# A change to a kernel

A Trainium2 kernel in raw Bass. Each change is traced through the code before it is run; then its result is given, and at the end why.

## The inputs

From the reference program:

~~~python
D_MODEL = 2048
BATCH = 1
SEQ = 256
DEPTH = 1
GRID_W = 64
WIN_R = 8
WIN_C = 16
ATTN_HEADS = 8
HEAD_DIM = 128
D_ATTN = ATTN_HEADS * HEAD_DIM
D_CONV = D_MODEL // 2
CONV_WIDTH = 31
CONV_PAD = CONV_WIDTH // 2
D_FF = -(-8 * D_MODEL // (3 * 256)) * 256
EPS = 1e-6
IN_SPLITS = [D_ATTN, D_ATTN, D_ATTN, D_CONV, D_CONV, D_MODEL, D_MODEL]
N_IN = sum(IN_SPLITS)
MIX_WIDTH = D_MODEL
DSWA_HEADS = (MIX_WIDTH // 2) // HEAD_DIM
DSWA_CONFIGS = ((128, 1), (512, 4), (2048, 16))
ROT_DIM = HEAD_DIM // 4
ROPE_THETA = 500000.0
MLA_HEADS = (MIX_WIDTH // 2) // HEAD_DIM
Q_LORA_RANK = 512
KV_LORA_RANK = 512
QK_NOPE_DIM = 128
QK_ROPE_DIM = 64
V_HEAD_DIM = 128
D_FF_2 = 4 * D_MODEL
Q_BLOCK = 128
NORM_EPS = 1e-6
NEG_INF = -1e30
A_WIDTH = DSWA_HEADS * HEAD_DIM
IN_SPLITS_2 = (A_WIDTH, 2 * A_WIDTH, 3 * A_WIDTH,
             3 * A_WIDTH + Q_LORA_RANK,
             3 * A_WIDTH + Q_LORA_RANK + KV_LORA_RANK)
_drawn_inputs = setup_inputs
def setup_inputs(seed=0):
    out = dict(first_inputs(seed))
    for name, value in second_inputs(seed + 1).items():
        if name != "x":
            out[name + "_2"] = value
    return out
def setup_inputs(seed=0):
    import zlib
    import numpy as np
    out = dict(_drawn_inputs(seed))
    spreads = {}
    factors = {'q_latent_norm_2': 5.379, 'kv_latent_norm_2': 2.881}
    for name, (base, spread) in spreads.items():
        noise = np.random.default_rng([zlib.crc32(name.encode()), seed]).standard_normal(out[name].shape)
        drawn = base * np.exp(spread * noise) if base else spread * noise
        out[name] = __import__('jax').numpy.asarray(drawn.astype(out[name].dtype))
    for name, factor in factors.items():
        out[name] = (out[name] * factor).astype(out[name].dtype)
    return out
~~~

## The kernel

This version passes the check below. Parts that the changes do not touch are left out, as marked.

~~~python
from contextlib import ExitStack
import concourse.bass as bass
from concourse import mybir
F32 = mybir.dt.float32
F32R = mybir.dt.float32r
I32 = mybir.dt.int32
ACT = mybir.ActivationFunctionType
ALU = mybir.AluOpType
AX_X = mybir.AxisListType.X
P = 128
T = 256
D = 2048
H = 8
DH = 128
D_CONV = 1024
TAPS = 31
PAD = TAPS // 2
# ... lines 18 to 23 left out
N = 512
AHEAD = 4
SCALE_A = DH ** -0.5
SCALE_B = (DH + ROPE_B) ** -0.5
STAGES = [("conv_in", 2, 16), ("qkv", 3, 16), ("gates", 4, 16), ("merge", 4, 8), ("out1", 2, 16),
          ("ff1", 11, 16), ("down1", 2, 44), ("latent", 1, 16), ("krope", 1, 1), ("aq", 1, 16),
          ("up_lat", 7, 2), ("akv", 2, 16), ("out2", 2, 16), ("up2a", 4, 16), ("down2a", 2, 32), ("up2b", 4, 16),
          ("down2b", 2, 32)]
C0 = {}
TOTAL = 0
for _name, _pairs, _per in STAGES:
    C0[_name] = TOTAL
# ... lines 36 to 42 stand in the diff
    _a += _na
    _b += _nb
_sums = [("x", 8), ("out1", 8), ("h1", 8), ("down1", 8), ("h2", 8), ("latent", 4), ("out2", 8), ("h3", 8),
         ("down2", 8)]
SUMS = {n: sum(k for _, k in _sums[:i + 1]) for i, (n, _) in enumerate(_sums)}
ORDER = [2, 3, 0, 1]
PERM = [2 * q + i for q in ORDER for i in range(2)]
G0 = {"x": 0, "z": 4, "merged": 6, "h1": 10, "f": 14, "h2": 25, "latent": 29, "h3": 31, "u0": 35, "u1": 43,
      "end": 51}
# ... lines 52 to 55 left out
GAINS = [("mix_pre_g", 16), ("ffn_pre_g", 16), ("norm_attn_pre_2", 16), ("norm_mlp_pre_2", 16),
         ("q_latent_norm_2", 4), ("kv_latent_norm_2", 4), ("conv_ln_g", 8), ("conv_ln_b", 8), ("b_dw", 8)]
GC = {}
_c = 0
for _name, _n in GAINS:
    GC[_name] = _c
    _c += _n
NGAIN = _c
TWO_PI = 6.283185307179586
PI_LO = 3.1415925
def build(nc, a, out):
    ctx = ExitStack()
    def sb(name, shape, dt=F32, c=ctx):
        return c.enter_context(nc.sbuf_tensor(name, shape, dt))
    def sem(name):
        return ctx.enter_context(nc.semaphore(name))
# ... lines 72 to 74 left out
    xh = sb("xh", [P, 16, T], F32R)
    xl = sb("xl", [P, 16, T], F32R)
    st = sb("st", [P, 2, 2, N])
    sg = sb("sg", [P, 2, N])
    ident = sb("ident", [P, P])
    ones = sb("ones", [P, P])
    gcol = sb("gcol", [P, NGAIN])
    ssq = sb("ssq", [P, 10, 2, 4])
# ... lines 83 to 86 left out
    s1 = ExitStack()
    gates = sb("gates", [P, 2, 4096], c=s1)
    qkv = sb("qkv", [P, 2, 3072], c=s1)
    cacc = sb("cacc", [P, 8, T], c=s1)
    oh = sb("oh", [P, 8, T], F32R, c=s1)
    ol = sb("ol", [P, 8, T], F32R, c=s1)
    bias = sb("bias", [P, 2, T], c=s1)
    bflip = sb("bflip", [P, 2, T], c=s1)
    qkt1 = sb("qkt1", [P, 2, T], c=s1)
    prob1 = sb("prob1", [P, 2, T], c=s1)
    pt1 = sb("pt1", [P, 2, T], c=s1)
# ... lines 98 to 103 stand in the diff
    cl = sb("cl", [P, 8, T], F32R, c=s1)
    s1b = ExitStack()
    zt = sb("zt", [P, 8, T + 2 * PAD], c=s1b)
    s1b.close()
    ch = sb("ch", [P, 8, T], F32R, c=s1)
    s1.close()
    s0 = ExitStack()
    xin = sb("xin", [P, 2, D], c=s0)
    gload = sb("gload", [P, P], c=s0)
# ... lines 113 to 116 left out
    hres = sb("hres", [P, 2, D])
    gpost = sb("gpost", [P, D])
# ... lines 119 to 145 left out
    acc = sb("acc", [P, 2, D], c=s4)
    s4.close()
    psA = ctx.enter_context(nc.psum_tensor("psA", [P, 2, N], F32))
    psB = ctx.enter_context(nc.psum_tensor("psB", [P, 2, N], F32))
    psT = ctx.enter_context(nc.psum_tensor("psT", [P, 2, N], F32))
    ps6 = ctx.enter_context(nc.psum_tensor("ps6", [P, N], F32))
    ps7 = ctx.enter_context(nc.psum_tensor("ps7", [P, N], F32))
# ... lines 153 to 155 left out
    used = sem("used")
    a_free = sem("a_free")
    b_free = sem("b_free")
    tsrc = sem("tsrc")
# ... lines 160 to 166 stand in the diff
    rp_in = sem("rp_in")
    mk_in = sem("mk_in")
    rp_out = sem("rp_out")
    bias_in = sem("bias_in")
    hres_in = sem("hres_in")
    gp_in = sem("gp_in")
    c2_in = sem("c2_in")
    zeroed = sem("zeroed")
    cols_t = sem("cols_t")
    cols_e = sem("cols_e")
    acs = sem("acs")
    var_ok = sem("var_ok")
    sq_ok = sem("sq_ok")
# ... lines 180 to 185 stand in the diff
    cv_ok = sem("cv_ok")
    cvv = sem("cvv")
    cvs = sem("cvs")
# ... lines 189 to 215 left out
    acc_ok = sem("acc_ok")
# ... lines 217 to 219 left out
    w_in, w_ao, w_co, w_out = (wview(a[n][0]) for n in ("w_in", "w_attn_o", "w_conv_o", "w_out"))
# ... lines 221 to 224 left out
    x_v = a["x"][0].rearrange("(m p) d -> p m d", p=P)
    out_v = out[0].rearrange("(m p) d -> p m d", p=P)
    block = ctx.enter_context(nc.Block())
    def flat(v):
        return v.rearrange("p a b -> p (a b)")
    def backwards(v):
        step, count = v.ap[-1]
        return bass.AP(v.tensor, v.offset + step * (count - 1), [list(d) for d in v.ap[:-1]] + [[-step, count]])
    def raw_value(b, per, it):
# ... lines 234 to 241 stand in the diff
            sp.dma_start(raw[:, b % 4, :].rearrange("p (k n) -> p k n", k=2), src).then_inc(raw_in[b % 4], 16)
        def pair(name, per, i, wa, ca, wb, cb, step, k0=0, perm=None):
            b = C0[name] - per
            for half, (w, c) in enumerate(((wa, ca), (wb, cb))):
                for k in range(per // 2):
                    load(b + half * per // 2 + k, per, i,
                         w[k0 + (perm[k] if perm else k), :, :, bass.ds(i * step + (c - step), N) if step else slice(c, c + N)])
        for j in range(2):
# ... lines 250 to 256 stand in the diff
            pair("gates", 16, i, w_in, 5120, w_in, 5120 + N, 1024)
        with sp.Fori(1, 5) as i:
            pair("merge", 8, i, w_ao, 0, w_co, 0, N)
        with sp.Fori(1, 3) as i:
            pair("out1", 16, i, w_out, 0, w_out, N, 1024)
# ... lines 262 to 266 left out
        sp.wait_ge(lo_ready, C0["krope"] - 3)
# ... lines 268 to 276 left out
        for g, (j, bank, rows) in enumerate(OUT2):
            c = 1024 * j + N * bank
            for k in range(4):
                load(C0["out2"] + 4 * g + k, 0, 0, w_out2[4 * rows + k, :, :, c:c + N])
        for half, (up, dn) in enumerate((("up2a", "down2a"), ("up2b", "down2b"))):
            with sp.Fori(1, 5) as i:
# ... lines 283 to 302 stand in the diff
        pool.dma_start(rload[0:120, 0:31], a["rpb"][0].rearrange("h r c -> (h r) c")).then_inc(rp_in, 16)
        pool.wait_ge(rp_in, 16)
        pool.wait_ge(zeroed, 1)
# ... lines 306 to 311 left out
        def head_bias(h):
            for r in range(4):
                src = bass.AP(rpb_tab.tensor, (15 * h + 7 - r) * 128, [[1, 64], [128, 4], [1, 64]])
                dst = bflip[64 * (r % 2):64 * (r % 2) + 64, r // 2, :].rearrange("p (i c) -> p i c", i=4)
                pool.dma_start(dst, src).then_inc(bias_in, 16)
            pool.wait_ge(bias_in, 64 * (h + 1))
            if h >= 1:
                pool.wait_ge(sm_ok, h)
            nc.gpsimd.tensor_tensor(bias[:].rearrange("p m (i c) -> p (m i) c", c=64),
# ... lines 321 to 327 stand in the diff
        pool.dma_start(gpost[:], a["mix_post_g"].partition_broadcast(P)).then_inc(gp_in, 16)
        pool.wait_ge(tsrc, G0["f"] - 4)
        pool.dma_start(gpost[:], a["ffn_post_g"].partition_broadcast(P)).then_inc(gp_in, 16)
        pool.wait_ge(tsrc, G0["latent"] - 4)
        pool.dma_start(gpost[:], a["norm_attn_post_2"].partition_broadcast(P)).then_inc(gp_in, 16)
# ... lines 333 to 336 left out
        def rope(x1, x2, f0, heads, r, step):
            n = heads * r
            for m in range(2):
# ... lines 340 to 347 left out
                nc.gpsimd.tensor_tensor(t[3], x1[:, m], sin, ALU.mult).then_inc(rot, 1)
                pool.wait_ge(rot, step[0] + 1)
                nc.gpsimd.tensor_tensor(x1[:, m], t[0], t[1], ALU.subtract)
                nc.gpsimd.tensor_tensor(x2[:, m], t[2], t[3], ALU.add).then_inc(rot, 1)
# ... lines 352 to 358 left out
        pool.wait_ge(a_free, A0["aq"] + 1)
        pool.wait_ge(b_free, B0["aq"] + 1)
        rope(heads_view(aqkv, 0, DH, 0, 16), heads_view(aqkv, 0, DH, 16, 16), 32, H, 16, step)
        pool.wait_ge(a_free, A0["up_lat"] + 2)
        pool.wait_ge(b_free, B0["up_lat"] + 1)
        rope(heads_view(uq, 0, 192, 128, 32), heads_view(uq, 0, 192, 160, 32), 0, H, 32, step)
        pool.wait_ge(a_free, A0["akv"] + 1)
        pool.wait_ge(b_free, B0["akv"] + 1)
        rope(heads_view(aqkv, 1024, DH, 0, 16), heads_view(aqkv, 1024, DH, 16, 16), 32, H, 16, step)
        pool.wait_ge(tsrc, G0["u0"] - 4)
        pool.dma_start(gpost[:], a["norm_mlp_post_2"].partition_broadcast(P)).then_inc(gp_in, 16)
    @block.scalar
    def _(act):
        def split(b, per=0, it=0):
            if b >= TOTAL:
                return
            act.wait_ge(raw_in[b % 4], raw_value(b, per, it))
            if b >= 4:
                act.wait_ge(used, b + per * it - 3)
            nc.scalar.activation(hi[:, b % 4, :], raw[:, b % 4, :], ACT.Copy).then_inc(hi_ready, 1)
        sums = [0]
        def square(src, dst, k):
            if sums[0] >= 2:
                act.wait_ge(acs, sums[0] - 1)
            nc.scalar.activation(dst, src, ACT.Square, accum_out=k).then_inc(acs, 1)
            sums[0] += 1
        def group_hi(g, dst, gain=None, when=None):
            act.wait_ge(tdone, g + 1 if when is None else when)
            if gain is None:
                nc.scalar.activation(flat(dst), flat(psT[:]), ACT.Copy).then_inc(thi, 1)
                return
            for j in range(4):
                ins = nc.scalar.activation(dst[:, j, :], psT[:, j // 2, T * (j % 2):T * (j % 2) + T], ACT.Copy,
                                           scale=gcol[:, gain + j:gain + j + 1])
            ins.then_inc(thi, 1)
        roots = [0]
        def root(k):
            act.wait_ge(var_ok, roots[0] + 1)
            nc.scalar.activation(stat[:, k, 1, :], stat[:, k, 0, :], ACT.Sqrt).then_inc(sq_ok, 1)
# ... lines 398 to 412 stand in the diff
            for c in range(16):
                if j == 1 and c == 1:
                    act.wait_ge(zeroed, 3)
# ... lines 416 to 432 stand in the diff
                if first and c == 1:
                    act.wait_ge(tdone, G0["z"] + 2)
                    nc.scalar.activation(zt[:, 4:6, PAD:PAD + T], psT[:, 0, :].rearrange("p (a t) -> p a t", a=2),
                                         ACT.Copy).then_inc(thi, 1)
                for half, ps, free in ((0, psA, a_free), (1, psB, b_free)):
                    if c == 7 + 8 * half:
                        act.wait_ge(used, b + 16 * it + c + 1)
                        for m in range(2):
                            ins = nc.scalar.activation(qkv[:, m, bass.ds(it * 1024 + N * half, N)], ps[:, m, :],
                                                       ACT.Copy, scale=rstd(0, m))
                        ins.then_inc(free, 1)
                split(b + c + AHEAD, 16, it)
# ... lines 445 to 460 left out
        def p_out(n, pt, busy, ps=ps6[:]):
# ... lines 462 to 464 left out
            nc.scalar.activation(flat(pt[:]), ps, ACT.Copy).then_inc(p_e, 1)
# ... lines 466 to 468 left out
        for j in range(4):
            b = C0["gates"] + 16 * j
            for c in range(16):
# ... lines 472 to 480 left out
                if s == 7:
                    ps, free = (psA, a_free) if c < 8 else (psB, b_free)
                    act.wait_ge(used, b + c + 1)
# ... lines 484 to 487 left out
                if j == 2 and c == 2:
                    act.wait_ge(xc_ok, 1)
                    nc.scalar.activation(csq[:], cacc[:], ACT.Square).then_inc(csq_ok, 1)
                if j == 2 and c == 8:
                    act.wait_ge(cvv, 1)
                    nc.scalar.activation(st[:, 0, 1, 0:T], st[:, 0, 0, 0:T], ACT.Sqrt).then_inc(cvs, 1)
                if j == 2 and c == 13:
                    act.wait_ge(xn_ok, 1)
                    for t in range(8):
                        ins = nc.scalar.activation(cacc[:, t, :], cacc[:, t, :], ACT.Silu,
                                                   bias=gcol[:, GC["conv_ln_b"] + t:GC["conv_ln_b"] + t + 1],
                                                   scale=gcol[:, GC["conv_ln_g"] + t:GC["conv_ln_g"] + t + 1])
                    ins.then_inc(sil_ok, 1)
                if j == 3 and c == 1:
                    act.wait_ge(sil_ok, 1)
                    nc.scalar.activation(ch[:], cacc[:], ACT.Copy).then_inc(ch_ok, 1)
# ... lines 504 to 514 left out
        def normed_pairs(name, per, k, before=None, begin=0, ends=None):
            ends = ends or [per // 2 - 1, per - 1, per + per // 2 - 1, 2 * per - 1]
            b = C0[name]
            for c in range(begin, 2 * per):
                if before is not None and c == 1:
                    before()
                if c in ends:
                    q = ends.index(c)
                    act.wait_ge(used, b + c + 1)
# ... lines 524 to 542 left out
        def ff1_pair(it, first):
            b = C0["ff1"]
            for c in range(6 if first else 0, 16):
                if not first and c == 1:
                    group_hi(0, fh[:, bass.ds(it * 4 - 4, 4), :], when=it + G0["f"])
                if c == 7:
# ... lines 549 to 551 left out
                    else:
                        act.wait_ge(acs, SUMS["h1"])
# ... lines 554 to 556 left out
                    ins.then_inc(a_free, 1)
# ... lines 558 to 570 left out
        def aqkv_half(b, c, p):
            for half, ps, free in ((0, psA, a_free), (1, psB, b_free)):
                if c == 7 + 8 * half:
                    act.wait_ge(used, b + c + 1)
# ... lines 575 to 578 left out
        for c in range(16):
            if c == 1:
                act.wait_ge(tsrc, G0["h3"] - 4)
# ... lines 582 to 594 left out
        for i in range(7):
# ... lines 596 to 598 left out
            act.wait_ge(used, C0["up_lat"] + 2 * i + 2)
# ... lines 600 to 621 left out
        for c in range(16):
            heads_slot(32 + c)
            for half, ps, free in ((0, psA, a_free), (1, psB, b_free)):
                if c == 3 + 4 * half:
                    act.wait_ge(used, C0["out2"] + c + 1)
# ... lines 627 to 630 left out
        def up_pair(name, it, first, g0, start):
            b = C0[name]
            for c in range(start if first else 0, 16):
# ... lines 634 to 637 left out
                for half, ps, free in ((0, psA, a_free), (1, psB, b_free)):
                    if c == 7 + 8 * half:
                        act.wait_ge(used, b + 16 * it + c + 1)
                        act.wait_ge(tdone, it * 2 + g0 + half - 1)
                        if first:
                            act.wait_ge(rs_ok, 9)
                        for m in range(2):
                            ins = nc.scalar.activation(st[:, half, m, :], ps[:, m, :], ACT.Relu, scale=rstd(8, m))
                        ins.then_inc(free, 1)
                split(b + c + AHEAD, 16, it)
        def down_pairs(name, g_last):
            for j in range(2):
                for c in range(32):
                    if j == 0 and c == 1:
                        group_hi(g_last, uh[:, 28:32, :])
                    split(C0[name] + 32 * j + c + AHEAD)
        up_pair("up2a", 0, True, G0["u0"], 6)
        with act.Fori(1, 4) as it:
            up_pair("up2a", it, False, G0["u0"], 0)
        down_pairs("down2a", G0["u0"] + 7)
        up_pair("up2b", 0, True, G0["u1"], 0)
# ... lines 659 to 666 stand in the diff
    @block.vector
    def _(v):
        chain = [0]
        def link(ins):
            chain[0] += 1
            ins.then_inc(vec, 1)
            v.wait_ge(vec, chain[0])
        def split(b, per=0, it=0):
            if b >= TOTAL:
                return
            v.wait_ge(hi_ready, b + per * it + 1)
            nc.vector.tensor_tensor(lo[:, b % 4, :], raw[:, b % 4, :], hi[:, b % 4, :].bitcast(F32),
                                    ALU.subtract).then_inc(lo_ready, 1)
        def group_lo(g, dst_l, dst_h, gain=None, when=None):
            v.wait_ge(thi, g + 1 if when is None else when)
            if gain is None:
                nc.vector.tensor_tensor(flat(dst_l), flat(psT[:]), flat(dst_h).bitcast(F32),
                                        ALU.subtract).then_inc(tlo, 1)
# ... lines 685 to 690 left out
            ins.then_inc(tlo, 1)
        roots = [0]
        def variance(k, width, parts, need):
            v.wait_ge(acs, need)
            link(nc.vector.tensor_reduce(stat[:, k, 1, :], ssq[:, k, :, 0:parts], AX_X, ALU.add))
            nc.vector.tensor_scalar(stat[:, k, 0, :], stat[:, k, 1, :], 1.0 / width, EPS, ALU.mult,
                                    ALU.add).then_inc(var_ok, 1)
# ... lines 698 to 706 left out
            inverse_root(stat[:, k, 0, :], stat[:, k, 1, :], stat[:, k, 2, :], stat[:, k, 1, :],
                         stat[:, k, 3, :]).then_inc(rs_ok, 1)
            v.wait_ge(rs_ok, roots[0])
# ... lines 710 to 722 stand in the diff
            v.wait_ge(thi, g + 1)
            v.wait_ge(zeroed, 3)
            nc.vector.tensor_copy(zt[:, t:t + 2, PAD:PAD + T],
                                  psT[:, 1, :].rearrange("p (a t) -> p a t", a=2)).then_inc(tlo, 1)
        for j in range(2):
            b = C0["conv_in"] + 16 * j
# ... lines 729 to 766 stand in the diff
                v.wait_ge(p_t, n)
            nc.vector.scalar_tensor_tensor(out=flat(prob[:]), in0=ps7[:], scalar=scale, in1=bias_,
                                           op0=ALU.mult, op1=ALU.add).then_inc(sm_ok, 1)
            v.wait_ge(sm_ok, n + 1)
            nc.vector.tensor_reduce(nmx[:], prob[:], AX_X, ALU.max, negate=True).then_inc(mx_ok, 1)
        def o_out(n, ost, first=False, ps=ps7):
# ... lines 773 to 785 left out
        for j in range(4):
            for c in range(16):
                n, s = 2 * j + c // 8, c % 8
                if s == 2:
                    v.wait_ge(bias_ok, n + 1)
                    softmax(n, prob1, SCALE_A, flat(bias[:]), first=(n == 0))
                if s == 3 and n:
# ... lines 793 to 804 stand in the diff
                    v.wait_ge(cv_ok, 1)
                    nc.vector.tensor_scalar(cv, psT[:, 1, 0:T], EPS, None, ALU.add).then_inc(cvv, 1)
                if j == 2 and c == 9:
                    v.wait_ge(cvs, 1)
                    link(inverse_root(cv, cs_, cy, ct_, cs_))
                if j == 2 and c == 11:
                    v.wait_ge(csq_ok, 1)
                    nc.vector.tensor_tensor(cacc[:], cacc[:], cs_.unsqueeze(1).to_broadcast([P, 8, T]),
                                            ALU.mult).then_inc(xn_ok, 1)
                if j == 3 and c == 3:
                    v.wait_ge(ch_ok, 1)
                    nc.vector.tensor_tensor(cl[:], cacc[:], ch[:].bitcast(F32), ALU.subtract).then_inc(cl_ok, 1)
                split(C0["gates"] + 16 * j + c + AHEAD)
        o_low(7, ol[:, 7, :], oh[:, 7, :])
        def merge_pair(it, first):
            b = C0["merge"]
            for c in range(8):
                if not first and c == 1:
                    group_lo(0, xl[:, bass.ds(it * 4 - 4, 4), :], xh[:, bass.ds(it * 4 - 4, 4), :],
                             when=it + G0["merged"])
                if c == 3:
                    v.wait_ge(used, b + 8 * it + 4)
# ... lines 827 to 829 left out
                    ins.then_inc(a_free, 1)
                if c == 7:
                    v.wait_ge(used, b + 8 * it + 8)
                    if not first:
                        v.wait_ge(tdone, it + G0["merged"])
                    v.wait_ge(a_free, it + A0["merge"] + 1)
# ... lines 836 to 840 left out
                    nc.vector.tensor_tensor(st[:, 0, :, :], st[:, 0, :, :], sg[:], ALU.add).then_inc(tsrc, 1)
# ... lines 842 to 845 left out
        def normed_pairs(name, per, k, gains_in, last_group=None, begin=0, ends=None):
# ... lines 847 to 849 left out
            for c in range(begin, 2 * per):
                if c == 1 and last_group is not None:
                    last_group()
                if c in ends:
                    half = ends.index(c)
                    v.wait_ge(acs, need + 2 * half + 2)
                    if half == 0:
                        v.wait_ge(gp_in, gains_in)
# ... lines 858 to 862 left out
                if c < 2 * per - 1:
                    split(b + c + AHEAD)
            variance(k, D, 4, SUMS[name])
            finish(k)
        def post(name, per, k, k_next, g0, gain, sums):
# ... lines 868 to 874 stand in the diff
                        v.wait_ge(tsrc, g0 + i - 4)
                    for m in range(2):
                        ins = nc.vector.scalar_tensor_tensor(out=sg[:, m, :], in0=ps[:, m, :], scalar=rstd(k, m),
                                                             in1=gpost[:, N * q:N * q + N], op0=ALU.mult,
                                                             op1=ALU.mult)
                    link(ins)
                    nc.vector.tensor_tensor(hres[:, :, N * q:N * q + N], hres[:, :, N * q:N * q + N], sg[:],
                                            ALU.add).then_inc(tsrc, 1)
                else:
                    for m in range(2):
                        ins = nc.vector.scalar_tensor_tensor(out=hres[:, m, N * q:N * q + N], in0=st[:, q, m, :],
# ... lines 886 to 901 stand in the diff
        v.wait_ge(hres_in, 16)
        post("out1", 16, 1, 2, G0["h1"], GC["ffn_pre_g"], SUMS["h1"])
        def ff1_pair(it, first):
            b = C0["ff1"]
            for c in range(6 if first else 0, 16):
                if not first and c == 1:
                    group_lo(0, fl[:, bass.ds(it * 4 - 4, 4), :], fh[:, bass.ds(it * 4 - 4, 4), :],
                             when=it + G0["f"])
                if c == 15:
                    v.wait_ge(used, b + 16 * it + 16)
                    v.wait_ge(a_free, it + A0["ff1"] + 1)
# ... lines 913 to 918 left out
                    ins.then_inc(tsrc, 1)
# ... lines 920 to 945 left out
        for c in range(6, 16):
            for half, ps in ((0, psA), (1, psB)):
                if c == 7 + 8 * half:
                    v.wait_ge(used, C0["latent"] + c + 1)
                    for m in range(2):
                        ins = nc.vector.tensor_scalar(st[:, half, m, :], ps[:, m, :], rstd(4, m), None, ALU.mult)
                    ins.then_inc(tsrc, 1)
# ... lines 953 to 955 left out
        v.wait_ge(used, C0["krope"] + 1)
# ... lines 957 to 987 left out
        def up_pair(name, it, first, g0, start):
            b = C0[name]
            for c in range(start if first else 0, 16):
                if not first and c == 1:
                    group_lo(0, ul[:, bass.ds(it * 8 - 4, 4), :], uh[:, bass.ds(it * 8 - 4, 4), :],
                             when=it * 2 + g0)
                if c == 9:
                    group_lo(0, ul[:, bass.ds(it * 8, 4), :], uh[:, bass.ds(it * 8, 4), :], when=it * 2 + g0 + 1)
                for half, free, f0 in ((0, a_free, A0[name]), (1, b_free, B0[name])):
                    if c == 7 + 8 * half:
                        v.wait_ge(free, it + f0 + 1)
# ... lines 999 to 1004 stand in the diff
                for c in range(32):
                    if j == 0 and c == 1:
                        group_lo(g_last, ul[:, 28:32, :], uh[:, 28:32, :])
                    for half, ps, free in ((0, psA, a_free), (1, psB, b_free)):
                        if c == 15 + 16 * half:
                            v.wait_ge(used, b + c + 1)
# ... lines 1011 to 1016 stand in the diff
        up_pair("up2a", 0, True, G0["u0"], 6)
        with v.Fori(1, 4) as it:
            up_pair("up2a", it, False, G0["u0"], 0)
        down_pairs("down2a", G0["u0"] + 7, False)
        up_pair("up2b", 0, True, G0["u1"], 0)
        with v.Fori(1, 4) as it:
            up_pair("up2b", it, False, G0["u1"], 0)
# ... lines 1024 to 1038 stand in the diff
            pe.wait_ge(lo_ready, b + per * it + 1)
            for i, k in enumerate(kts):
                w_h, w_l = hi[:, b % 4, N * i:N * i + N], lo[:, b % 4, N * i:N * i + N]
                for m in range(2):
# ... lines 1043 to 1046 left out
            ins.then_inc(used, 1)
        def group_t(g, src, when=None):
            if not (isinstance(g, int) and g == 0):
                pe.wait_ge(tlo, g)
            if when is not None:
                pe.wait_ge(tsrc, when)
            for j in range(4):
                for m in range(2):
                    ins = nc.tensor.transpose(psT[:, j // 2, T * (j % 2) + P * m:T * (j % 2) + P * m + P],
                                              src[:, m, P * j:P * j + P], ident[:])
            ins.then_inc(tdone, 1)
        def pair(name, per, it, x_h, x_l, a_wait, b_wait, hook=None, perm=None, k0=0, start=None):
            half = per // 2
            for c in range(per):
                if start is not None:
                    start(c)
                for first, ps, wait in ((0, psA, a_wait), (half, psB, b_wait)):
                    if c == first and wait is not None:
                        pe.wait_ge(*wait)
                k = c % half
                kk = 2 * (perm[k] if perm else k)
                chunk(psB if c >= half else psA, x_h, x_l, (kk, kk + 1), k == 0, k == half - 1, C0[name] + c,
                      per, it)
# ... lines 1070 to 1093 stand in the diff
            if bank6 is not None:
                pe.wait_ge(*bank6)
            for i, of in enumerate((q_of, k_of)):
                for m in range(2):
# ... lines 1098 to 1135 left out
        for j in range(4):
            def hook(c, j=j):
                n, s = 2 * j + c // 8, c % 8
                if s == 0:
                    if n == 0:
                        pe.wait_ge(b_free, B0["gates"])
# ... lines 1142 to 1146 left out
                if s == 3 and n:
                    o_turn(n - 1, ost1, ps6, (qk_e, n + 1))
                if s == 5:
                    p_turn(n, prob1, ps6, (o_lo, n) if n else None)
# ... lines 1151 to 1157 stand in the diff
                        ins = nc.tensor.matmul(psT[:, 0, 0:T], ones[:], cacc[:, t, :], start=(t == 0),
                                               stop=(t == 7))
                    ins.then_inc(mu_ok, 1)
                if j == 2 and c == 5:
# ... lines 1162 to 1170 left out
        def merge_pair(it, first):
            for c in range(8):
                if c == 0:
                    pe.wait_ge(a_free, it + A0["merge"])
                if c == 4 and first:
                    pe.wait_ge(b_free, B0["merge"])
# ... lines 1177 to 1183 left out
        def need_last(g, c0):
            return lambda c: pe.wait_ge(tlo, g + 1) if c == c0 else None
        def post(g0):
            group_t(g0, hres[:, :, N * ORDER[0]:N * ORDER[0] + N], when=g0 - 3)
            def start(c):
                if c % 2 == 0 and c // 2 < 4:
                    i = c // 2
                    pe.wait_ge(tlo, g0 + i + 1)
# ... lines 1192 to 1217 left out
        ins.then_inc(used, 1)
# ... lines 1219 to 1223 left out
        pe.wait_ge(tlo, G0["latent"] + 2)
# ... lines 1225 to 1234 left out
        def heads_slot(slot):
            for n in head_steps(slot, 5):
                o_turn(n, ost2, psT[:, 0, T:2 * T], None)
            for n in head_steps(slot, 4):
                if n < 15:
                    pe.wait_ge(qk_e, n + 2)
                if n == 20:
                    pe.wait_ge(b_free, B0["akv"] + 2)
# ... lines 1243 to 1245 left out
                else:
                    if n == 16:
                        pe.wait_ge(a_free, A0["akv"] + 2)
# ... lines 1249 to 1298 left out
        for half, (up, dn, u) in enumerate((("up2a", "down2a", "u0"), ("up2b", "down2b", "u1"))):
# ... lines 1300 to 1317 left out
def shape_constants():
# ... lines 1319 to 1324 left out
    count = (causal & (q - k <= 128)).astype(int) + (causal & ((q - k) % 4 == 0)) + (causal & ((q - k) % 16 == 0))
# ... lines 1326 to 1351 left out
~~~

## The check

Each version is built for the chip and then run in the instruction-level simulator with its race detector on. The run must end, and the outputs must be finite and agree with the reference within bounds. A version can fail by a data race, a semaphore race, a deadlock, NaN or inf, wrong values, a read of memory that it has not written, or a refusal by the build. The simulator fills memory that was never written with NaN and refuses most reads of bytes that still belong to an earlier tile. The race detector takes semaphore waits and drains, with what follows from them, as order. Queue order serves between TensorE's matmuls and transposes, except in the row-tile case below; on another engine it does not order a compute instruction's write after an earlier compute instruction's read, whatever the distance. It also counts as data races, when nothing orders them, two engines on one PSUM bank and 32-partition quadrant, reads included; two matmuls from different row tiles of one tiling mode into one bank and quadrant; and two Pool instructions in which different Q7 cores both read or both write the same 16 partitions, the cores being counted from each operand's start partition. A wait on an engine's compute instruction covers its earlier compute instructions. Most reads of SBUF or PSUM bytes last written under another tensor's name are refused, padding included.

## Change 1, to the kernel above

~~~diff
--- before.py
+++ after.py
@@ -36,7 +36,7 @@
     TOTAL += _pairs * _per
 A0, B0 = {}, {}
 _a = _b = 0
-for _name, _na, _nb in [("conv_in", 0, 2), ("qkv", 3, 3), ("gates", 4, 4), ("merge", 4, 0), ("out1", 1, 1),
+for _name, _na, _nb in [("conv_in", 2, 0), ("qkv", 3, 3), ("gates", 4, 4), ("merge", 4, 0), ("out1", 1, 1),
                         ("ff1", 11, 0), ("down1", 1, 1), ("latent", 0, 0), ("aq", 1, 1), ("up_lat", 4, 3),
                         ("akv", 2, 2), ("out2", 2, 2), ("up2a", 4, 4), ("down2a", 2, 2), ("up2b", 4, 4), ("down2b", 2, 2)]:
     A0[_name], B0[_name] = _a, _b
@@ -98,6 +98,7 @@
     ost1 = sb("ost1", [P, 2, DH], c=s1)
     wdw = sb("wdw", [P, 8, 32], c=s1)
     maskna = sb("maskna", [P, 64], c=s1)
+    ptmp = sb("ptmp", [P, 2, T], c=s1)
     s1a = ExitStack()
     csq = sb("csq", [P, 8, T], c=s1a)
     s1a.close()
@@ -160,7 +161,7 @@
     tdone = sem("tdone")
     thi = sem("thi")
     tlo = sem("tlo")
-    x_in = sem("x_in")
+    x_in = [sem(f"x_in{i}") for i in range(4)]
     id_in = sem("id_in")
     gl_in = sem("gl_in")
     dw_in = sem("dw_in")
@@ -180,6 +181,7 @@
     rs_ok = sem("rs_ok")
     mrg = sem("mrg")
     tap = sem("tap")
+    ptap = sem("ptap")
     mu_ok = sem("mu_ok")
     xc_ok = sem("xc_ok")
     csq_ok = sem("csq_ok")
@@ -234,8 +236,10 @@
         return 16 * (b // 4 + 1) + 4 * per * it
     @block.sync
     def _(sp):
-        sp.dma_start(xin[:], x_v).then_inc(x_in, 16)
-        sp.dma_start(ident[:], a["ident"]).then_inc(id_in, 16)
+        for q in range(4):
+            sp.dma_start(xin[:, :, N * q:N * q + N], x_v[:, :, N * q:N * q + N]).then_inc(x_in[q], 16)
+            if q == 0:
+                sp.dma_start(ident[:], a["ident"]).then_inc(id_in, 16)
         def load(b, per, i, src):
             if not isinstance(i, int) or b + per * i >= 4:
                 sp.wait_ge(lo_ready, i * per + (b - 3))
@@ -250,7 +254,8 @@
             b = C0["conv_in"] + 16 * j
             for i in range(2):
                 for k in range(8):
-                    load(b + 8 * i + k, 0, 0, w_in[k, :, :, 3072 + 1024 * i + N * j:3072 + 1024 * i + N * j + N])
+                    c = 3072 + 1024 * (1 - i) + N * j
+                    load(b + 8 * i + k, 0, 0, w_in[k, :, :, c:c + N])
         with sp.Fori(1, 4) as i:
             pair("qkv", 16, i, w_in, 0, w_in, N, 1024)
         with sp.Fori(1, 5) as i:
@@ -283,20 +288,20 @@
                 pair(up, 16, i, w_up2, 4096 * half, w_up2, 4096 * half + N, 1024, perm=PERM)
             with sp.Fori(1, 3) as i:
                 pair(dn, 32, i, w_dn2, 0, w_dn2, N, 1024, k0=16 * half)
-        for g in range(4):
-            sp.wait_ge(tsrc, G0["end"] - 3 + g)
+        for i, g in enumerate((3, 0, 1, 2)):
+            sp.wait_ge(tsrc, G0["end"] - 3 + i)
             sp.dma_start(out_v[:, :, N * g:N * g + N], hres[:, :, N * g:N * g + N]).then_inc(out_in, 16)
         sp.wait_ge(out_in, 64)
     @block.gpsimd
     def _(pool):
+        col = 0
+        for name, n in GAINS:
+            pool.dma_start(gload[col:col + n, :], a[name][0].rearrange("(k p) -> k p", p=P)).then_inc(gl_in, 16)
+            col += n
         nc.gpsimd.memset(rpad[:], 0.0).then_inc(zeroed, 1)
         nc.gpsimd.memset(dwload[:], 0.0).then_inc(zeroed, 1)
         nc.gpsimd.memset(zt[:], 0.0).then_inc(zeroed, 1)
         nc.gpsimd.memset(ones[:], 1.0 / D_CONV).then_inc(zeroed, 1)
-        col = 0
-        for name, n in GAINS:
-            pool.dma_start(gload[col:col + n, :], a[name][0].rearrange("(k p) -> k p", p=P)).then_inc(gl_in, 16)
-            col += n
         pool.wait_ge(zeroed, 2)
         pool.dma_start(dwload[0:TAPS, :], a["w_dw"][0]).then_inc(dw_in, 16)
         pool.dma_start(maskna[:], a["mask_na"]).then_inc(mk_in, 16)
@@ -321,7 +326,22 @@
                                     backwards(bflip[:].rearrange("p m (i c) -> p (m i) c", c=64)),
                                     maskq, ALU.add).then_inc(bias_ok, 1)
             pool.wait_ge(bias_ok, h + 1)
-        for h in range(H):
+        head_bias(0)
+        pool.wait_ge(cols_e, 2)
+        pool.wait_ge(tlo, G0["z"] + 2)
+        wide = [P, 2, T]
+        nc.gpsimd.tensor_tensor(cacc[:, 6:8, :], zt[:, 6:8, 0:T], wdw[:, 6:8, 0:1].to_broadcast(wide),
+                                ALU.mult).then_inc(ptap, 1)
+        pool.wait_ge(ptap, 1)
+        b_dw = gcol[:, GC["b_dw"] + 6:GC["b_dw"] + 8].unsqueeze(2).to_broadcast(wide)
+        nc.gpsimd.tensor_tensor(cacc[:, 6:8, :], cacc[:, 6:8, :], b_dw, ALU.add).then_inc(ptap, 1)
+        with pool.Fori(1, TAPS) as i:
+            pool.wait_ge(ptap, i * 2)
+            nc.gpsimd.tensor_tensor(ptmp[:], zt[:, 6:8, bass.ds(i, T)],
+                                    wdw[:, 6:8, bass.ds(i, 1)].to_broadcast(wide), ALU.mult).then_inc(ptap, 1)
+            pool.wait_ge(ptap, i * 2 + 1)
+            nc.gpsimd.tensor_tensor(cacc[:, 6:8, :], cacc[:, 6:8, :], ptmp[:], ALU.add).then_inc(ptap, 1)
+        for h in range(1, H):
             head_bias(h)
         pool.wait_ge(tsrc, G0["h1"] - 4)
         pool.dma_start(hres[:], x_v).then_inc(hres_in, 16)
@@ -398,15 +418,15 @@
             roots[0] += 1
         def rstd(k, m):
             return stat[:, k, 3, m:m + 1]
-        for c in range(AHEAD):
-            split(c)
-        act.wait_ge(x_in, 16)
-        for m in range(2):
-            for q in range(4):
-                square(xin[:, m, N * q:N * q + N], sg[:, q % 2, :], ssq[:, 0, m, q:q + 1])
         act.wait_ge(cols_e, 1)
         for g in range(4):
             group_hi(g, xh[:, 4 * g:4 * g + 4, :], GC["mix_pre_g"] + 4 * g)
+            split(2 * g)
+            split(2 * g + 1)
+        for q in range(4):
+            act.wait_ge(x_in[q], 16)
+            for m in range(2):
+                square(xin[:, m, N * q:N * q + N], sg[:, m, :], ssq[:, 0, m, q:q + 1])
         root(0)
         for j in range(2):
             b = C0["conv_in"] + 16 * j
@@ -416,17 +436,18 @@
                     act.wait_ge(tdone, G0["z"] + 1)
                     nc.scalar.activation(zt[:, 0:2, PAD:PAD + T], psT[:, 0, :].rearrange("p (a t) -> p a t", a=2),
                                          ACT.Copy).then_inc(thi, 1)
-                if c == 15:
-                    act.wait_ge(used, b + 16)
+                if c == 7:
+                    act.wait_ge(used, b + 8)
                     if j == 0:
                         act.wait_ge(rs_ok, 1)
                         act.wait_ge(acs, SUMS["x"])
                     else:
                         act.wait_ge(tsrc, 1)
                     for m in range(2):
-                        ins = nc.scalar.activation(sg[:, m, :], psB[:, m, :], ACT.Sigmoid, scale=rstd(0, m))
-                    ins.then_inc(b_free, 1)
-                split(b + c + AHEAD)
+                        ins = nc.scalar.activation(sg[:, m, :], psA[:, m, :], ACT.Sigmoid, scale=rstd(0, m))
+                    ins.then_inc(a_free, 1)
+                if j or c >= 4:
+                    split(b + c + AHEAD)
         def qkv_pair(it, first):
             b = C0["qkv"]
             for c in range(16):
@@ -659,8 +680,8 @@
         with act.Fori(1, 4) as it:
             up_pair("up2b", it, False, G0["u1"], 0)
         down_pairs("down2b", G0["u1"] + 7)
-        act.wait_ge(acc_ok, 4)
         for q in range(4):
+            act.wait_ge(acc_ok, q + 1)
             for m in range(2):
                 square(acc[:, m, N * q:N * q + N], sg[:, m, :], ssq[:, 9, m, q:q + 1])
         root(9)
@@ -710,13 +731,12 @@
         def rstd(k, m):
             return stat[:, k, 3, m:m + 1]
         v.wait_ge(cols_t, 1)
-        nc.vector.tensor_copy(gcol[:], ps7[:, 0:NGAIN])
-        nc.vector.tensor_copy(flat(wdw[:]), ps6[:, 0:256]).then_inc(cols_e, 1)
+        nc.vector.tensor_copy(gcol[:], ps7[:, 0:NGAIN]).then_inc(cols_e, 1)
         v.wait_ge(cols_e, 1)
-        for c in range(AHEAD):
-            split(c)
         for g in range(4):
             group_lo(g, xl[:, 4 * g:4 * g + 4, :], xh[:, 4 * g:4 * g + 4, :], GC["mix_pre_g"] + 4 * g)
+            split(2 * g)
+            split(2 * g + 1)
         variance(0, D, 4, SUMS["x"])
         finish(0)
         def z_out(g, t):
@@ -729,38 +749,42 @@
             for c in range(16):
                 if j == 1 and c == 1:
                     z_out(G0["z"], 2)
+                if j == 1 and c == 3:
+                    v.wait_ge(cols_t, 2)
+                    nc.vector.tensor_copy(flat(wdw[:]), ps6[:, 0:256]).then_inc(cols_e, 1)
                 if c == 15:
                     v.wait_ge(used, b + 16)
-                    v.wait_ge(b_free, B0["conv_in"] + j + 1)
-                    for m in range(2):
-                        ins = nc.vector.scalar_tensor_tensor(out=st[:, j, m, :], in0=psA[:, m, :],
+                    v.wait_ge(a_free, A0["conv_in"] + j + 1)
+                    for m in range(2):
+                        ins = nc.vector.scalar_tensor_tensor(out=st[:, j, m, :], in0=psB[:, m, :],
                                                              scalar=rstd(0, m), in1=sg[:, m, :],
                                                              op0=ALU.mult, op1=ALU.mult)
                     ins.then_inc(tsrc, 1)
-                split(b + c + AHEAD)
-        def conv_tap(ct, count, i):
-            z = zt[:, bass.ds(ct, 1), i:i + T].rearrange("p a t -> p (a t)")
-            acc_ = cacc[:, bass.ds(ct, 1), :].rearrange("p a t -> p (a t)")
-            w = wdw[:, bass.ds(ct, 1), i:i + 1].rearrange("p a t -> p (a t)")
-            if i == 0:
-                bdw = gcol[:, bass.ds(ct + GC["b_dw"], 1)]
-                nc.vector.tensor_scalar(acc_, z, w, bdw, ALU.mult, ALU.add).then_inc(tap, 1)
+                if j or c >= 4:
+                    split(b + c + AHEAD)
+        def conv_taps(slot):
+            if slot >= 2 * TAPS:
                 return
-            v.wait_ge(tap, count)
-            nc.vector.scalar_tensor_tensor(out=acc_, in0=z, scalar=w, in1=acc_, op0=ALU.mult,
-                                           op1=ALU.add).then_inc(tap, 1)
-        def qkv_pair(it, first):
-            for c in range(16):
-                if first and c == 1:
-                    z_out(G0["z"] + 1, 6)
-                if first and c == 2:
-                    v.wait_ge(tlo, G0["z"] + 2)
-                for i in range(4 * c, min(4 * c + 4, 2 * TAPS)):
-                    conv_tap(it * 2 + i // TAPS, it * (2 * TAPS) + i, i % TAPS)
-                split(C0["qkv"] + c + AHEAD, 16, it)
-        qkv_pair(0, True)
-        with v.Fori(1, 3) as it:
-            qkv_pair(it, False)
+            i = slot % TAPS
+            for r in range(3):
+                ct = 3 * (slot // TAPS) + r
+                if i == 0:
+                    c = GC["b_dw"] + ct
+                    nc.vector.tensor_scalar(cacc[:, ct, :], zt[:, ct, 0:T], wdw[:, ct, 0:1], gcol[:, c:c + 1],
+                                            ALU.mult, ALU.add).then_inc(tap, 1)
+                else:
+                    v.wait_ge(tap, 3 * slot + r - 2)
+                    nc.vector.scalar_tensor_tensor(out=cacc[:, ct, :], in0=zt[:, ct, i:i + T],
+                                                   scalar=wdw[:, ct, i:i + 1], in1=cacc[:, ct, :], op0=ALU.mult,
+                                                   op1=ALU.add).then_inc(tap, 1)
+        v.wait_ge(cols_e, 2)
+        for c in range(48):
+            if c == 1:
+                z_out(G0["z"] + 1, 6)
+            if c == 2:
+                v.wait_ge(tlo, G0["z"] + 2)
+            conv_taps(c)
+            split(C0["qkv"] + c + AHEAD)
         def softmax(n, prob, scale, bias_, first=False):
             v.wait_ge(sc_ok, n + 1)
             if not first:
@@ -793,12 +817,11 @@
                     o_low(n - 1, ol[:, n - 1, :], oh[:, n - 1, :])
                 if s == 7:
                     o_out(n, ost1, first=(n == 0))
-                if j < 2:
-                    for i in range(2 * c, min(2 * c + 2, TAPS)):
-                        conv_tap(6 + j, (6 + j) * TAPS + i, i)
+                conv_taps(48 + 16 * j + c)
                 if j == 2 and c == 1:
                     v.wait_ge(mu_ok, 1)
-                    v.wait_ge(tap, 8 * TAPS)
+                    v.wait_ge(tap, 6 * TAPS)
+                    v.wait_ge(ptap, 2 * TAPS)
                     nc.vector.tensor_tensor(cacc[:], cacc[:], psT[:, 0, 0:T].unsqueeze(1).to_broadcast([P, 8, T]),
                                             ALU.subtract).then_inc(xc_ok, 1)
                 if j == 2 and c == 7:
@@ -868,7 +891,8 @@
             def low(i):
                 q = ORDER[i]
                 group_lo(g0 + i, xl[:, 4 * q:4 * q + 4, :], xh[:, 4 * q:4 * q + 4, :], gain + 4 * q)
-            for i, q in enumerate(ORDER):
+            def make(i):
+                q = ORDER[i]
                 if q >= 2:
                     ps = psA if q == 2 else psB
                     if i:
@@ -886,16 +910,17 @@
                                                              scalar=rstd(k, m), in1=hres[:, m, N * q:N * q + N],
                                                              op0=ALU.mult, op1=ALU.add)
                     ins.then_inc(tsrc, 1)
-                if i == 0:
-                    split(C0[name] + 2 * per - 1 + AHEAD)
-                else:
-                    low(i - 1)
-                if i >= 2:
-                    split(C0[name] + 2 * per + 2 * i - 4 + AHEAD)
-                    split(C0[name] + 2 * per + 2 * i - 3 + AHEAD)
-            low(3)
-            split(C0[name] + 2 * per + 4 + AHEAD)
-            split(C0[name] + 2 * per + 5 + AHEAD)
+            c = C0[name] + 2 * per + AHEAD
+            make(0)
+            make(1)
+            low(0)
+            split(c - 1)
+            for i in (1, 2, 3):
+                if i < 3:
+                    make(i + 1)
+                low(i)
+                split(c + 2 * i - 2)
+                split(c + 2 * i - 1)
             variance(k_next, D, 4, sums)
             finish(k_next)
         normed_pairs("out1", 16, 1, 16, lambda: group_lo(9, xl[:, 12:16, :], xh[:, 12:16, :]))
@@ -999,6 +1024,12 @@
                         nc.vector.tensor_tensor(st[:, half, :, :], st[:, half, :, :], st[:, half, :, :],
                                                 ALU.mult).then_inc(tsrc, 1)
                 split(b + c + AHEAD, 16, it)
+        def gained(q):
+            v.wait_ge(acs, SUMS["h3"] + 2 * q + 2)
+            v.wait_ge(gp_in, 64)
+            for m in range(2):
+                part = acc[:, m, N * q:N * q + N]
+                nc.vector.tensor_tensor(part, part, gpost[:, N * q:N * q + N], ALU.mult)
         def down_pairs(name, g_last, add):
             for j in range(2):
                 b = C0[name] + 32 * j
@@ -1011,6 +1042,8 @@
                             dst = acc[:, :, N * (2 * j + half):N * (2 * j + half) + N]
                             if add:
                                 nc.vector.tensor_tensor(dst, dst, ps[:], ALU.add).then_inc(acc_ok, 1)
+                                if 2 * j + half:
+                                    gained(2 * j + half - 1)
                             else:
                                 nc.vector.tensor_copy(dst, ps[:]).then_inc(free, 1)
                     split(b + c + AHEAD)
@@ -1024,15 +1057,18 @@
         down_pairs("down2b", G0["u1"] + 7, True)
         variance(9, D, 4, SUMS["down2"])
         finish(9)
-        v.wait_ge(gp_in, 64)
-        for q in range(4):
+        for m in range(2):
+            part = acc[:, m, 3 * N:]
+            ins = nc.vector.scalar_tensor_tensor(out=part, in0=part, scalar=rstd(9, m), in1=gpost[:, 3 * N:],
+                                                 op0=ALU.mult, op1=ALU.mult)
+        link(ins)
+        nc.vector.tensor_tensor(hres[:, :, 3 * N:], hres[:, :, 3 * N:], acc[:, :, 3 * N:], ALU.add).then_inc(tsrc, 1)
+        for q in range(3):
             for m in range(2):
-                part = acc[:, m, N * q:N * q + N]
-                ins = nc.vector.scalar_tensor_tensor(out=part, in0=part, scalar=rstd(9, m),
-                                                     in1=gpost[:, N * q:N * q + N], op0=ALU.mult, op1=ALU.mult)
-            link(ins)
-            nc.vector.tensor_tensor(hres[:, :, N * q:N * q + N], hres[:, :, N * q:N * q + N],
-                                    acc[:, :, N * q:N * q + N], ALU.add).then_inc(tsrc, 1)
+                part = hres[:, m, N * q:N * q + N]
+                ins = nc.vector.scalar_tensor_tensor(out=part, in0=acc[:, m, N * q:N * q + N], scalar=rstd(9, m),
+                                                     in1=part, op0=ALU.mult, op1=ALU.add)
+            ins.then_inc(tsrc, 1)
     @block.tensor
     def _(pe):
         def chunk(out_, x_h, x_l, kts, first, last, b, per=0, it=0):
@@ -1070,24 +1106,29 @@
                 if hook is not None:
                     hook(c)
         pe.wait_ge(id_in, 16)
+        pe.wait_ge(x_in[0], 16)
+        group_t(0, xin[:, :, 0:N])
         pe.wait_ge(gl_in, 16 * len(GAINS))
-        nc.tensor.transpose(ps7[:, 0:NGAIN], gload[0:NGAIN, :], ident[0:NGAIN, 0:NGAIN])
+        nc.tensor.transpose(ps7[:, 0:NGAIN], gload[0:NGAIN, :], ident[0:NGAIN, 0:NGAIN]).then_inc(cols_t, 1)
+        def x_start(c):
+            if c % 2 == 0 and c < 8:
+                g = c // 2
+                pe.wait_ge(tlo, g + 1)
+                if g < 3:
+                    pe.wait_ge(x_in[g + 1], 16)
+                    group_t(g + 1, xin[:, :, N * g + N:N * g + 2 * N])
+        def z_hook(g):
+            return lambda c: group_t(g, st[:, g - G0["z"], :, :], when=g - 3) if c == 1 else None
+        def pair_at(off, *args, **kw):
+            C0["_"] = off
+            pair("_", *args, **kw)
+        pair("conv_in", 16, 0, xh, xl, None, None, start=x_start)
         pe.wait_ge(dw_in, 16)
         for t in range(8):
             ins = nc.tensor.transpose(ps6[:, 32 * t:32 * t + 32], dwload[:, P * t:P * t + P], ident[0:32, 0:32])
         ins.then_inc(cols_t, 1)
-        pe.wait_ge(x_in, 16)
-        for g in range(4):
-            group_t(g, xin[:, :, N * g:N * g + N])
-        pe.wait_ge(tlo, 4)
-        def z_hook(g):
-            return lambda c: group_t(g, st[:, g - G0["z"], :, :], when=g - 3) if c == 1 else None
-        pair("conv_in", 16, 0, xh, xl, None, None)
-        def pair_at(off, *args, **kw):
-            C0["_"] = off
-            pair("_", *args, **kw)
-        pair_at(C0["conv_in"] + 16, 16, 0, xh, xl, (tsrc, 1), (b_free, 1), z_hook(4))
-        pair("qkv", 16, 0, xh, xl, (tsrc, 2), (b_free, B0["qkv"]), z_hook(5))
+        pair_at(C0["conv_in"] + 16, 16, 0, xh, xl, (a_free, 1), (tsrc, 1), z_hook(4))
+        pair("qkv", 16, 0, xh, xl, (a_free, A0["qkv"]), (tsrc, 2), z_hook(5))
         with pe.Fori(1, 3) as it:
             pair("qkv", 16, it, xh, xl, (a_free, it + A0["qkv"]), (b_free, it + B0["qkv"]))
         def qk_turn(n, q_of, k_of, bank6):
@@ -1151,7 +1192,8 @@
                 if s == 7:
                     values(n, pt1, ps7, lambda k: qkv[:, k, 2048 + DH * n:2048 + DH * n + DH])
                 if j == 2 and c == 0:
-                    pe.wait_ge(tap, 8 * TAPS)
+                    pe.wait_ge(tap, 6 * TAPS)
+                    pe.wait_ge(ptap, 2 * TAPS)
                     pe.wait_ge(tlo, G0["merged"])
                     pe.wait_ge(zeroed, 4)
                     for t in range(8):
~~~

### Trace

1. The hunks in order.
   - Counter table: `conv_in` becomes (2, 0), so conv_in releases move from `b_free` to `a_free`.
   - New SBUF tensor `ptmp` [P,2,T] in s1, ahead of the s1a, s1b and `ch` overlays.
   - `x_in` becomes four semaphores; `ptap` is new; x loads in four column pieces.
   - Conv_in weights: the half with base 4096 goes first (psA), the half with base 3072 second (psB).
   - Final stores go in order 3, 0, 1, 2.
   - Pool: gain loads move ahead of the memsets; taps for channel tiles 6 and 7 run on Pool after `head_bias(0)`.
   - Scalar: startup order, sigmoid from psA at c == 7, per-quarter squares of acc.
   - Vector: gcol copy alone, wdw copy later, `conv_taps`, `post` reordered, `gained`, new tail.
   - Tensor: transposes of x interleaved with conv_in, dwload transposes moved after pair 0, waits swapped, `ptap` wait added.

2. Counters. Before, A0["qkv"] = 0 and B0["qkv"] = 2; now they are 2 and 0. Vector no longer increments for conv_in, and Scalar gives `a_free` 1 and 2. Later stages use A0/B0 symbolically. Tensor qkv pair 0 waits (a_free, 2) for psA and (tsrc, 2) for psB. Sigmoid j=1 reads psA and releases at 2; Vector's product j=1 reads psB and increments tsrc to 2. For conv_in j=1, psA waits a_free 1 and psB waits tsrc 1. Each wait covers the last reader of its bank.

3. Startup on Tensor. id_in, x_in[0], transposes of group 0 into psT, tdone 1. Then gains: transpose into ps7, cols_t 1. Vector copies gcol, cols_e 1. Scalar waits cols_e 1, group_hi(0) waits tdone 1, thi 1. Vector group_lo(0) waits thi 1, tlo 1. Scalar split(0), split(1); Vector likewise. Tensor x_start(0): tlo 1, x_in[1], group_t(1), which waits tlo 1; tdone 2; chunk 0 needs lo_ready 1. Chunk 0 uses kts 0,1 of group 0; chunk 1 kts 2,3. At c=2, tlo 2, meaning Vector has done group 1 after its splits 0 and 1. Group g covers kts 4g..4g+3 and chunks 2g, 2g+1. At c=6, tlo 4 and no further transpose. Chunks 8..15 use xh and xl covered by tlo 4. Pair 0 at c=8 has no psB wait and is the first use.

4. Startup splits: do they deadlock? Scalar splits 0..7 before the squares. split(4) waits `used` ≥ 1 and raw_in[0] for b=4. raw b=4 is loaded after lo_ready ≥ 1. Chunk 0 needs tlo 1 and lo_ready 1: both given. split(4) follows group_hi(2), which waits tdone 3, issued at x_start(2), after chunks 0 and 1. split(7) needs used 4, chunk 3. Chunk 3 follows x_start(2), which needs x_in[2] and tlo 2; no dependence on split 4. Group 3 waits tdone 4, issued at c=4 once tlo 3 holds; tlo 3 is Vector group_lo(2), before its split(4). Chunk 4 needs lo_ready 5 from split(4). Closed without a cycle. Splits then resume: j=0 runs from c=4 with split(8); c=0..3 would be 4..7, already done. Vector has the same guard. Coverage is exact.

5. Scalar squares come after group_hi(3) and split(7). Scratch `sg[:, m, :]`: sum n waits acs n-1 for n≥2, so the same slot two sums earlier is finished. ssq writes are 8. Vector variance waits acs 8. Root and inverse follow, rs_ok 1. Sigmoid at c=7 waits `used` b+8, rs_ok 1, acs 8. Scalar at c=4..6 splits 8..10: used 5..7, which need chunks 4..6 and lo_ready 5..7, from Vector's splits before variance. Scalar root(0) waits var_ok before c=4; var_ok needs acs 8, already issued. Sound. For j=1, sigmoid writes sg after tsrc 1, so Vector's read of sg is over.

6. Vector product c=15: waits used b+16 and a_free j+1. Does Scalar issue a_free j+1 before it needs anything from that product? It does at c=7. Gate check: psA holds columns 3072+1024=4096, psB holds 3072. Previously psB (i=1) was 4096 and sigmoided. The same math holds.

7. psT during conv_in and z. Group 4 transpose (z_hook c==1 in pair j=1) waits tlo 4 and tsrc 1; tdone 5 = G0["z"]+1. Scalar copies bank 0 to zt[0:2], Vector bank 1 to zt[2:4]. Scalar's j==1, c==1 requires zeroed 3. Unchanged in form.

8. gload and the memset move. gload is in s0 with xin; it is written by DMAs on Pool's queue now before the memsets. Do rpad, dwload or zt alias gload? zt is in s1b and closed before s0 opens inside the outer context; s1 is also closed before s0. Hence xin may overlie s1 tensors in address, as s0 is opened after s1.close(). Question: does zt's address range overlap xin's, whose reads last until x transposes and squares? s1 begins where the common tensors end, and xin [P,2,2048] f32 = 16 KiB starts there too, over `gates` (32 KiB). gload takes the next 512 B, also in gates. Lines 113 to 116 add others, presumably rload and dwload; sizes unseen. zt lies past gates 32K, qkv 24K, cacc 8K, oh/ol 16K: 80 KiB onward, plus. The memset targets and the gload DMAs do not meet in printed lines. DMA regions of rload to 120 rows likewise.

9. dwload transposed later: does anything overwrite dwload or ps6 before? ps6's first reader is Vector wdw at j=1, c=3, cols_t 2. Tensor transposes follow pair 0; dwload lives in s0 near 16.5 KiB, over gates; gates is first written by Scalar in the gates stage. qkv begins 32 KiB in; s0 extent: xin 16384, gload 512, dwload [.,1024] 4096, rload and rpad of unseen but small size. The first qkv write follows `used` of qkv, after the dwload transposes on Tensor. ps6 reuse by qk in the gates stage comes much later. ps7: gcol copied before cols_e 1; the first ps7 use later is p turn, far after; Vector's copy precedes tlo increments Tensor waits on.

10. gcol consumers. Scalar waits cols_e 1. Vector waits cols_e 1. Pool waits cols_e 2: gcol and wdw both covered. Is cols_e's 2 ordered after 1 for Scalar's wait of 1? Both increments come from Vector in order; Vector waits cols_e 1 first. No ambiguity. cols_t's two increments come from Tensor in order; in j=1, c=3 Vector blocks until the transposes, which precede Tensor pair 1. Splits for pair 1 chunks 0..3 exist already, so no cycle. dw_in is given by Pool, which waits zeroed 2 only.

11. Pool `head_bias(0)` precedes taps. Lines 306 to 311 wait for rpad/rp_out; head 0 needs no sm_ok. bflip, bias and maskna are s1 tensors, for head 0 written at the same point as before. Taps wait tlo G0["z"]+2 = 6. Vector z_out(5, 6) gives tlo 6: zt[6:8] written by Vector. Indices match: Pool reads zt 6:8, all with pads. Pads come from Pool's memset; is it ordered for the eight cores? Each core handles its own partitions; further, Vector's z_out waits zeroed 3 and Pool waits tlo 6, so it is transitively covered.

12. Pool loop values. ptap 1 after the multiply, 2 after the bias. i=1: waits 2, writes ptmp, 3; waits 3, add, 4. i=15: waits 30, 31, 32. i=30: waits 60, 61, 62. Total 62 = 2·TAPS. ptmp's rewrite follows the add that read it. Window i=30: columns 30..285 of 286. wdw [P,8,32] index 30 fits. Operands are SBUF with broadcast free dims and dim 0 partitions; legal on GpSimd. The sum is bias plus each tap: right values.

13. Did Pool's delay stall others? bias for head 1 waits for Pool's taps; Vector gates n=1 waits bias_ok 2. Pool depends only on tlo 6, cols_e 2 and itself. head_bias(1) waits sm_ok 1, from Vector at n=0 using bias_ok 1. No cycle. `ptap` waits at j==2 on Tensor and Vector come later.

14. Vector conv_taps. Slot = c, 0..47 in qkv, then 48+16j+c in gates: j=0 gives 48..63, active to 61. tap wait 3·slot+r-2: slot 1, r=0: 1, the slot 0 r=0 increment. r=2: 3. Slot 31: i=0, ct 3..5, no wait, different tiles. Slot 32, r=0: 94; increments after slot 31 r=0 = 94. Slot 61, r=2: 183, total 186 = 6·TAPS. Slot 0 reads ct 0..2; zt[0:2] was written by Scalar for G0["z"]. Question: has Vector waited on Scalar's zt[0:2], and its own zt[2]? z_out waits thi g+1: thi 5 is incremented by Scalar's zt[0:2] copy, and z_out(4) at j=1,c=1 waits thi ≥ 5. zt[2] was written by Vector z_out(4), tlo 5. Slot 0 is the first statement of c=0; the tlo 6 wait is at c==2. Which wait before slot 0 covers tlo 5? Vector at c=0: `v.wait_ge(cols_e, 2)`. The cols_e 2 increment comes from the wdw copy, a Vector instruction issued at j=1, c=3, after z_out(4) at c=1. A wait on an engine's compute instruction covers its earlier compute instructions, so zt[2] is ordered. Slot 1 ct 2 too. Slots up to 30 touch ct 0..2 only; ct 3 is from slot 31, after tlo 6.

15. cacc and its overlays. Vector writes cacc[0:6], Pool cacc[6:8]. Is cacc's address free of s0 readers? cacc starts 56 KiB into s1; unchanged start. Adding ptmp moves csq, cl and zt by 2 KiB. The overlays s1a, zt and ch: csq (8 KiB) is placed after ptmp and closed, then `cl` (8 KiB) is placed in s1 at the same address as csq. cl is written at j=3, after csq reads. zt follows cl and ch overlies zt; ch written at j=3,c=1 after sil_ok. Did Pool's reads of zt end before ch writes? Vector's xc needs ptap 62 and ch follows through xc_ok, csq and sil_ok. Closed.

16. Space. ptmp adds 2 KiB to s1; the largest later scopes are hidden, so a total cannot be formed from printed lines.

17. `post` reorder. make(0), make(1), low(0), split(c-1), low(1) after make(2), and so on. make(i) for q≥2, i=1 waits tsrc g0+i-4 = g0-3. The sg reuse: make(1) writes sg while make(0)'s add reads it; tsrc ≥ g0-3 is make(0)'s increment. For q<2 it reads st, ready. Do makes overwrite anything Tensor still reads? They write hres columns and, for q ≥ 2, sg, which Tensor does not read. Splits: old order c-1, then at i=2: offsets 0,1; i=3: 2,3; end: 4,5. New: i=1: 0,1; i=2: 2,3; i=3: 4,5. The count is equal. split offset 0 waits hi_ready only, from Scalar; Scalar's post in lines 504 to 542 is hidden, but it depends on thi/tdone, which need tlo and tsrc. Scalar's split for c-1+... needs `used` of the next stage's chunks, which start once tlo g0+1: low(0), before it. Offset 1 at b = next+5 needs used next+2, chunks 0,1 of group 0: chunk 0 starts after tlo g0+1. Tensor start(0) issues group_t(g0+1) needing tsrc g0-2: make(1) done. Good. Offset 2,3 need used up to chunk 3, which needs tlo g0+2: low(1), before. Sound.

18. Tail: squares of acc q wait acc_ok q+1. gained(q) waits acs SUMS["h3"]+2q+2: both squares of q done, then multiplies acc q by gpost in place. gained(0) is at q=1, (1) at 2, (2) at 3. Does Scalar reach the squares? Scalar's down_pairs("down2b") loops complete 64 chunks of splits before the first square. gained(0) executes in Vector at j=0, c == 31, before split(b+31+AHEAD). It waits for acs h3+2, issued by Scalar only after `down_pairs` ends, whose last live split is b = TOTAL-1. Scalar's split(b) waits used b-3, which needs Tensor chunk b-4, which needs lo_ready b-3 from Vector. Vector stopped at gained(0) in chunk C0+31, so lo_ready stands at C0+35 (blocks to C0+34 split). Tensor can finish chunk C0+34 at most, and `used` reaches C0+35. Scalar then meets split(C0+39), which needs used C0+36; moreover raw for C0+39 needs lo_ready C0+36. Neither arrives. Could a hidden Scalar line square earlier? Scalar's `down_pairs` is printed whole; it has only group_hi and split. SUMS["h3"] counts all sums before down2, so no other sum can supply acs h3+2: the down2 sums are exactly the last 8.

19. A check of that count: SUMS["h3"] = 8·5+4+8+8 = 60; down2 gives 61..68. gained(0) waits 62. Sums come in the order listed, and Scalar's squares of h3 precede up2a. The value 62 therefore requires the squares after down2b. Vector waits for Scalar, Scalar for Tensor's `used`, Tensor for Vector's lo_ready: a closed cycle on every schedule.

20. Forecast: the startup, Pool taps and `post` reorder hold where printed. The first fault should be a stop at down2b, chunk 31, when Vector enters `gained(0)`. It is certain unless an earlier race appears, and none was found.

Verdict before the run: it deadlocks (chance of passing: 4 in 100).

### Result

The version deadlocked.

~~~text
DeadlockException: Deadlock detected!
simulate(): machine quiescent with 40 timeline(s) still parked — deadlock:
  core 0 I-16684: parked on SemWait { wait: SyncWait { sync_type: semaphore, id: 105, ant_name: Some("lo_ready"), wait_mode: sem_ge_imm, wait_value: Some(811), wait_reg: None }, receive_overhead_ns: 29 }
  core 0 I-167
~~~

## Trying a fix

Step 18 found this fault. `C0["down2b"]` is 775, so `lo_ready` 811 is Tensor's wait for chunk 810, whose low split follows `gained(0)`. The message is cut before the other waits. Scalar must square finished quarters inside its `down2b` loop.

~~~diff
--- before.py
+++ after.py
@@ -667,9 +667,15 @@
                         ins.then_inc(free, 1)
                 split(b + c + AHEAD, 16, it)
-        def down_pairs(name, g_last):
+        def quarter(q):
+            act.wait_ge(acc_ok, q + 1)
+            for m in range(2):
+                square(acc[:, m, N * q:N * q + N], sg[:, m, :], ssq[:, 9, m, q:q + 1])
+        def down_pairs(name, g_last, squares=False):
             for j in range(2):
                 for c in range(32):
                     if j == 0 and c == 1:
                         group_hi(g_last, uh[:, 28:32, :])
+                    if squares and c % 16 == 1 and 2 * j + c // 16:
+                        quarter(2 * j + c // 16 - 1)
                     split(C0[name] + 32 * j + c + AHEAD)
         up_pair("up2a", 0, True, G0["u0"], 6)
@@ -680,9 +686,6 @@
         with act.Fori(1, 4) as it:
             up_pair("up2b", it, False, G0["u1"], 0)
-        down_pairs("down2b", G0["u1"] + 7)
-        for q in range(4):
-            act.wait_ge(acc_ok, q + 1)
-            for m in range(2):
-                square(acc[:, m, N * q:N * q + N], sg[:, m, :], ssq[:, 9, m, q:q + 1])
+        down_pairs("down2b", G0["u1"] + 7, True)
+        quarter(3)
         root(9)
     @block.vector
~~~

Scalar squares quarters 0, 1 and 2 at chunks 17, 33 and 49 of `down2b`, while `gained` needs them at 31, 47 and 63. Each `acc_ok` comes two chunks before its square, from chunks already split, so no new cycle forms. The eight sums keep their order and `sg` has no other printed user there. The remaining risk is a race that the deadlock hid, in the new tail; it looks small. Chance of passing: 85 in 100.

The patched version passed the check.

The run confirms that squaring quarters 0 to 2 inside Scalar's loop ends the deadlock, with the outputs within bounds; the patched version was not run on a chip. It cures the fault and gives up no part of the change; `gained` stays where it was.

## Why change 1 failed

The deciding rule comes from the code: each engine's queue runs in program order, so a wait inside a loop cannot be met by work that another queue reaches only after a loop of its own, if that loop needs what the waiting queue issues after the wait. Before the change, Vector waited for these squares only in `variance(9, ...)`, after its last split. A chip would hang too; the Trainium skill's "Debugging Trainium Hangs" names unsatisfiable semaphore waits as a usual cause. No chip was run.

The trace in hindsight. The forecast was right. Steps 18 and 19 decided it and hold. One detail of step 2 is false: it says that Vector no longer increments for conv_in. Vector's product incremented `tsrc` before the change and still does, and it never incremented `a_free` or `b_free` there; the counts in step 2 stand. One detail of step 9 is false too: it calls the p turn the first later use of ps7. The printed calls give `p_turn` the bank ps6, and `softmax` reads its scores from ps7 at s == 2, before the p turn at s == 5. That use is still in the gates stage, long after the gcol copy, so the conclusion stands. The result settles the doubt in step 18 whether an earlier sum could release `gained(0)`: none did. Steps 8, 9, 11, 16 and 17 rested partly on left-out lines (the s0 tensors' extents, the rpad waits, the space total, Scalar's and TensorE's parts of `post`). The patched version keeps those startup, tap and `post` changes and passed.

To carry over. When a wait on another engine's result is moved into a loop that also feeds that engine's pipeline, check where that engine issues the result. If it does so only after its own loop, count how far the splits ahead let it run.
